# A change to a kernel

A Trainium2 kernel in raw Bass. Each change is traced through the code before it is run; then its result is given, and at the end why.

## The inputs

From the reference program:

~~~python
D_MODEL = 1024
BATCH = 1
SEQ = 256
DEPTH = 2
N_A_LAYERS = DEPTH // 2
N_B_LAYERS = DEPTH - N_A_LAYERS
N_DENSE = (DEPTH + 1) // 2
N_MOE = DEPTH // 2
D_RNN = D_MODEL
N_LRU_BLOCKS = 8
LRU_BW = D_RNN // N_LRU_BLOCKS
CONV_W = 4
LRU_C = 8.0
N_HEADS = 16
HEAD_DIM = 64
D_ATTN = N_HEADS * HEAD_DIM
Q_BLOCK = 128
D_FF = 2816
N_EXPERTS = 8
TOP_K = 2
D_EXP = 3584
EPS = 1e-6
kernel_name = "yoco_rglru_fox_moe_hybrid"
_drawn_inputs = setup_inputs
def setup_inputs(seed: int = 0) -> dict:
    key = jax.random.key(seed)
    ks = jax.random.split(key, 24)
    f32 = jnp.float32
    def nrm(k, shape, fan_in):
        return jax.random.normal(k, shape, f32) * (fan_in ** -0.5)
    x = jax.random.normal(ks[0], (BATCH, SEQ, D_MODEL), f32)
    norm_g = 1.0 + 0.02 * jax.random.normal(ks[1], (DEPTH, 2, D_MODEL), f32)
    lru_w_in = nrm(ks[2], (N_A_LAYERS, D_MODEL, 2 * D_RNN), D_MODEL)
    lru_conv_w = nrm(ks[3], (N_A_LAYERS, CONV_W, D_RNN), CONV_W)
    lru_conv_b = 0.02 * jax.random.normal(ks[4], (N_A_LAYERS, D_RNN), f32)
    lru_gate_w = nrm(ks[5], (N_A_LAYERS, 2, N_LRU_BLOCKS, LRU_BW, LRU_BW), LRU_BW)
    lru_gate_b = 0.1 * jax.random.normal(ks[6], (N_A_LAYERS, 2, D_RNN), f32)
    u = jax.random.uniform(ks[7], (N_A_LAYERS, D_RNN), f32, minval=0.9, maxval=0.999)
    s = u ** (1.0 / LRU_C)
    lru_lambda = jnp.log(s) - jnp.log1p(-s)
    lru_w_out = nrm(ks[8], (N_A_LAYERS, D_RNN, D_MODEL), D_RNN)
    kv_norm_g = 1.0 + 0.02 * jax.random.normal(ks[9], (D_MODEL,), f32)
    w_kvf = nrm(ks[10], (D_MODEL, 2 * D_ATTN + N_HEADS), D_MODEL)
    b_f = 3.0 + 0.5 * jax.random.normal(ks[11], (N_HEADS,), f32)
    fox_w_qg = nrm(ks[12], (N_B_LAYERS, D_MODEL, 2 * D_ATTN), D_MODEL)
    fox_w_o = nrm(ks[13], (N_B_LAYERS, D_ATTN, D_MODEL), D_ATTN)
    mlp_w_gu = nrm(ks[14], (N_DENSE, D_MODEL, 2 * D_FF), D_MODEL)
    mlp_w_down = nrm(ks[15], (N_DENSE, D_FF, D_MODEL), D_FF)
    moe_router = nrm(ks[16], (N_MOE, D_MODEL, N_EXPERTS), D_MODEL)
    moe_w_gu = nrm(ks[17], (N_MOE, N_EXPERTS, D_MODEL, 2 * D_EXP), D_MODEL)
    moe_w_down = nrm(ks[18], (N_MOE, N_EXPERTS, D_EXP, D_MODEL), D_EXP)
    final_norm_g = 1.0 + 0.02 * jax.random.normal(ks[19], (D_MODEL,), f32)
    return {"x": x, "norm_g": norm_g, "lru_w_in": lru_w_in, "lru_conv_w": lru_conv_w,
            "lru_conv_b": lru_conv_b, "lru_gate_w": lru_gate_w, "lru_gate_b": lru_gate_b,
            "lru_lambda": lru_lambda, "lru_w_out": lru_w_out, "kv_norm_g": kv_norm_g,
            "w_kvf": w_kvf, "b_f": b_f, "fox_w_qg": fox_w_qg, "fox_w_o": fox_w_o,
            "mlp_w_gu": mlp_w_gu, "mlp_w_down": mlp_w_down, "moe_router": moe_router,
            "moe_w_gu": moe_w_gu, "moe_w_down": moe_w_down, "final_norm_g": final_norm_g}
def setup_inputs(seed=0):
    import zlib
    import numpy as np
    out = dict(_drawn_inputs(seed))
    spreads = {}
    factors = {'kv_norm_g': 3.728, 'final_norm_g': 2.83}
    for name, (base, spread) in spreads.items():
        noise = np.random.default_rng([zlib.crc32(name.encode()), seed]).standard_normal(out[name].shape)
        drawn = base * np.exp(spread * noise) if base else spread * noise
        out[name] = __import__('jax').numpy.asarray(drawn.astype(out[name].dtype))
    for name, factor in factors.items():
        out[name] = (out[name] * factor).astype(out[name].dtype)
    return out
~~~

## The kernel

This version passes the check below. Parts that the changes do not touch are left out, as marked.

~~~python
from contextlib import ExitStack
import concourse.bass as bass
from concourse import mybir
P = 128
D = 1024
T = 256
NT = T // P
KD = D // P
NHEADS = 16
HD = D // NHEADS
D_FF = 2816
D_EXP = 3584
NE = 8
EPS = 1e-6
# ... lines 15 to 17 left out
UW = 2048
RAW = 6
SPL = 3
LEAD = SPL - 1
HALF = D // 2
PS = 4
NPH = NHEADS // 2
# ... lines 25 to 27 left out
U_V = U_FF + 3 * PAIRS
U_K, U_Q, U_G, U_O = U_V + 4, U_V + 8, U_V + 12, U_V + 16
U_MOE = U_O + 4
JU = 42
J6 = JU // RAW
NPAIR = 4
WIDE = 1024
# ... lines 35 to 45 left out
R_NORM, R_KVN, R_CB, R_CW, R_GB, R_LAM, R_END = 0, 32, 40, 48, 80, 96, 104
def yoco_kernel(nc, x_in, norm_g, lru_w_in, lru_conv_w, lru_conv_b, lru_gate_w, lru_gate_b, lru_lambda,
# ... lines 48 to 50 left out
    ALU, ACT, AX = mybir.AluOpType, mybir.ActivationFunctionType, mybir.AxisListType
    ctx = ExitStack()
    with ctx:
        def sb(name, shape, dt=f32, into=ctx):
            return into.enter_context(nc.sbuf_tensor(name, shape, dt))
        def sem(name):
            return ctx.enter_context(nc.semaphore(name))
        raw = sb("raw", [P, RAW, UW])
        w_hi = sb("w_hi", [P, SPL, UW], f32r)
        w_lo = sb("w_lo", [P, SPL, UW], f32r)
        act_hi = sb("act_hi", [P, KD, T], f32r)
        act_lo = sb("act_lo", [P, KD, T], f32r)
        alt_hi = sb("alt_hi", [P, KD, T], f32r)
        alt_lo = sb("alt_lo", [P, KD, T], f32r)
        x = sb("x", [P, NT, D])
        xs = sb("xs", [P, NT, D])
        ident = sb("ident", [P, P])
        ones = sb("ones", [P, T])
        upto = sb("upto", [P, P])
        before = sb("before", [P, P])
# ... lines 71 to 78 left out
        rt_g = sb("rt_g", [P, KD, NE])
# ... lines 80 to 84 left out
        neghalf = sb("neghalf", [P, NT])
# ... lines 86 to 91 left out
        route = sb("route", [P, 12, NT, NE])
        top8 = sb("top8", [P, NT, 8])
        rcol = sb("rcol", [P, 4, NT])
        top2 = sb("top2", [P, NT, 8])
        ms3 = sb("ms3", [P, 2, NT])
        rstd3 = sb("rstd3", [P, NT])
        slot0 = sb("slot0", [P, NT])
        pick = sb("pick", [P, 2, NT, NE])
        row_f = sb("row_f", [P, 4, 2, NT])
        row_i = sb("row_i", [P, 2, NT], i32)
        prod = sb("prod", [P, 2, NT, NE])
        gate_t = sb("gate_t", [P, 2, NT])
        first_row = sb("first_row", [P, NT, NE])
        zeros = sb("zeros", [P, D])
        njobs_f = sb("njobs_f", [P, 2])
# ... lines 107 to 119 left out
        with ExitStack() as att:
            k_T = sb("k_T", [P, KD, T], f32, att)
            q_T = sb("q_T", [P, KD, T], f32, att)
            v_sb = sb("v_sb", [P, NT, D], f32, att)
            f_s = sb("f_s", [NHEADS, 8, T], f32, att)
            c_neg = sb("c_neg", [P, T], f32r, att)
            c_sel = sb("c_sel", [P, NPH, P], f32r, att)
            prob = sb("prob", [P, PS, 3 * P], f32, att)
# ... lines 128 to 133 stand in the diff
            silu = sb("silu", [P, WIDE], f32, ffn)
            hid = sb("hid", [P, WIDE], f32, ffn)
            tok = sb("tok", [P, D], f32, ffn)
            y_sb = sb("y_sb", [P, D], f32, ffn)
            sel = sb("sel", [P, NT, P], f32r, ffn)
            sel_f = sb("sel_f", [P, NT, P], f32, ffn)
            sel_T = sb("sel_T", [P, T], f32r, ffn)
            gfin_bc = sb("gfin_bc", [P, D], f32, ffn)
            gmoe_bc = sb("gmoe_bc", [P, D], f32, ffn)
            xs_g = sb("xs_g", [P, NT, D], f32, ffn)
        banks2 = [ctx.enter_context(nc.psum_tensor(f"bank{2 * i}_{2 * i + 1}", [P, WIDE], f32)) for i in range(4)]
# ... lines 145 to 149 left out
        bank = [banks2[i // 2][:, (i % 2) * 512:(i % 2 + 1) * 512] for i in range(8)]
# ... lines 151 to 153 left out
        hi_done, lo_done, unit_used = sem("hi_done"), sem("lo_done"), sem("unit_used")
        x0_loaded, x1_loaded, rows_loaded, bf_loaded, gatew_loaded = (sem(n) for n in ("x0_loaded", "x1_loaded", "rows_loaded", "bf_loaded", "gatew_loaded"))
        first_hi, first_lo, rstd0_ready, msq0_ready = sem("first_hi"), sem("first_lo"), sem("rstd0_ready"), sem("msq0_ready")
        smallw_loaded, gfin_loaded, stored = (sem(n) for n in ("smallw_loaded", "gfin_loaded", "stored"))
        blank, consts = sem("blank"), sem("consts")
        rows_T, cols_ready = sem("rows_T"), sem("cols_ready")
        small_hi, small_lo = sem("small_hi"), sem("small_lo")
        lam_abs, lam_exp = sem("lam_abs"), sem("lam_exp")
        sq_act, sq_dve, msq_ready, rstd_ready, xs_ready = (sem(n) for n in ("sq_act", "sq_dve", "msq_ready", "rstd_ready", "xs_ready"))
        ms_ready, rms_ready, xs_act_ready, w_part, d_part, hT_done = (sem(n) for n in ("ms_ready", "rms_ready", "xs_act_ready", "w_part", "d_part", "hT_done"))
        norm_T, act_hi_done, act_lo_done = sem("norm_T"), sem("act_hi_done"), sem("act_lo_done")
        link_v = sem("link_v")
        tap_ready, xc_ready, gates_done, half_ready = (sem(n) for n in ("tap_ready", "xc_ready", "gates_done", "half_ready"))
        sig_done, loga_ready, decay_done, bx_done, sqrt_done, gelu_done = (sem(n) for n in ("sig_done", "loga_ready", "decay_done", "bx_done", "sqrt_done", "gelu_done"))
        yl_ready, alt_hi_done, alt_lo_done, x_added = (sem(n) for n in ("yl_ready", "alt_hi_done", "alt_lo_done", "x_added"))
        silu_done, h_done, hid_hi_done, hid_lo_done = (sem(n) for n in ("silu_done", "h_done", "hid_hi_done", "hid_lo_done"))
        f_done, f_abs, f_exp, c_blank, c_ready, c_hi_done, c_lo_done, c_sel_ready = (sem(n) for n in ("f_done", "f_abs", "f_exp", "c_blank", "c_ready", "c_hi_done", "c_lo_done", "c_sel_ready"))
        k_ready, v_ready, q_ready, tg_ready = (sem(n) for n in ("k_ready", "v_ready", "q_ready", "tg_ready"))
# ... lines 172 to 178 stand in the diff
        sell_built, sell_T, selT_ready, yhi_done, ylo_done, scattered = (sem(n) for n in ("sell_built", "sell_T", "selT_ready", "yhi_done", "ylo_done", "scattered"))
        y_back = [[sem(f"y_back{t}{c}") for c in range(2)] for t in range(NT)]
        e_silu, e_h, e_T, e_hid_hi, e_hid_lo = (sem(n) for n in ("e_silu", "e_h", "e_T", "e_hid_hi", "e_hid_lo"))
        x_final, out_ready = sem("x_final"), sem("out_ready")
        def cols256(w, c):
            return w.rearrange("(k p) n -> p k n", p=P)[:, :, bass.ds(c * 256, 256)]
        def square(w, col_half, k_half):
            return w.rearrange("(k p) n -> p k n", p=P)[:, 4 * k_half:4 * k_half + 4, HALF * col_half:HALF * col_half + HALF]
# ... lines 187 to 202 left out
        def _(sp):
            def load(u, n, width, src):
                if not (isinstance(n, int) and u + RAW * n < RAW):
                    sp.wait_ge(lo_done, units(u, n) - RAW + 1)
                dst = raw[:, u % RAW, :].rearrange("p (k n) -> p k n", n=width)
# ... lines 208 to 233 left out
            def expert_unit(e, k):
                for p in range(NPAIR):
                    n = GU_UNITS[p]
                    for at, part in ((G_AT[p], 0), (U_AT[p], D_EXP)):
                        if at <= k < at + n:
                            kt, width = (2, WIDE) if n == 4 else (4, 512)
                            lo = part + WIDE * p
# ... lines 241 to 259 left out
        def _(pool):
# ... lines 261 to 281 left out
            for t, (squared, ready) in enumerate(((sq_act, rstd0_ready), (sq_dve, rstd_ready))):
                pool.wait_ge(squared, 1)
                g.tensor_scalar(msq[:, 0, t:t + 1], ss[:, 0, t:t + 1], 1.0 / D, EPS, ALU.mult, ALU.add).then_inc(msq0_ready, 1)
                pool.wait_ge(msq0_ready, t + 1)
                g.tensor_tensor(rstd[:, 0, t:t + 1], msq[:, 0, t:t + 1], neghalf[:, 0:1], ALU.pow).then_inc(ready, 1)
            pool.dma_start(wf_raw[:], w_kvf.rearrange("(k p) n -> p k n", p=P)[:, :, 2 * D:]).then_inc(smallw_loaded, 16)
# ... lines 288 to 291 left out
            pool.wait_ge(unit_used, U_FF + 5)
            for b in range(ROWS // P):
                pool.dma_start(tok_rows[b * P:(b + 1) * P, :], zeros[:]).then_inc(tok_blank, 16)
            inverse_rms(2)
            pool.wait_ge(unit_used, U_K + 1)
            for b in range(ROWS // P):
                pool.dma_start(y_rows[b * P:(b + 1) * P, :], zeros[:]).then_inc(y_blank, 16)
# ... lines 299 to 313 stand in the diff
            pool.wait_ge(xsg_ready, NT)
            for t in range(NT):
                for c in range(2):
                    g.indirect_dma_start(out=tok_rows[:, :], out_offset=bass.IndirectOffsetOnAxis(ap=row_i[:, c, t:t + 1], axis=0),
                                         in_=xs_g[:, t, :], in_offset=None).then_inc(tok_sent, 16)
            pool.wait_ge(tok_sent, 4 * 16)
            pool.wait_ge(njobs_ready, 1)
            pair = pool.value_load(last_pair[0:1, 0:1], min_val=NE // 2 - 1, max_val=NE - 1)
            pool.wait_ge(y_stored, 32 * pair + 17)
            g.tensor_tensor(zeros[:, 0:2], neghalf[:], neghalf[:], ALU.add).then_inc(y_most_stored, 1)
# ... lines 324 to 334 left out
        def _(act):
            a = nc.scalar
            def split_hi(u, n=0):
                act.wait_ge(raw_full[u % RAW], raw_count(u, n))
                if not (isinstance(n, int) and u + RAW * n < SPL):
                    act.wait_ge(unit_used, units(u, n) - SPL + 1)
                a.activation(w_hi[:, u % SPL, :], raw[:, u % RAW, :], ACT.Copy).then_inc(hi_done, 1)
            def squares(n):
                a.activation(xs[:, 0, :], x[:, 0, :], ACT.Square, accum_out=ss[:, n, 0:1]).then_inc(sq_act, 1)
            def norm_hi(gain, hi):
                for c in range(KD):
                    if c % 2 == 0:
                        act.wait_ge(norm_T, c // 2 + 1)
                    a.activation(hi[:, c, :], bank[c // 2][:, (c % 2) * T:(c % 2 + 1) * T], ACT.Copy,
                                 scale=cols[:, gain + c:gain + c + 1]).then_inc(act_hi_done, 1)
            def block_hi(n, t, gain, hi):
                for c in range(KD):
                    if c % 2 == 0:
                        act.wait_ge(norm_T, 4 + 8 * (n - 1) + 4 * t + c // 2 + 1)
                    lo = (c % 2) * T + t * P
                    a.activation(hi[:, c, t * P:(t + 1) * P], bank[4 + c // 2][:, lo:lo + P], ACT.Copy,
                                 scale=cols[:, gain + c:gain + c + 1]).then_inc(act_hi_done, 1)
# ... lines 357 to 376 left out
            def last_tap(u):
                act.wait_ge(unit_used, u + 1)
                for f in range(2):
                    c = 2 * u + f
                    tap = R_CW + KD * (CONV_W - 1) + c
                    a.activation(xc[:, c, :], bank[4 + u][:, f * T:(f + 1) * T], ACT.Identity, scale=cols[:, tap:tap + 1],
                                 bias=cols[:, R_CB + c:R_CB + c + 1]).then_inc(tap_ready, 1)
            def gate_tanhs(j):
                act.wait_ge(half_ready, 1)
                for c in (2 * j, 2 * j + 1):
# ... lines 387 to 390 left out
                    a.activation(i_sb[:, j % 2, c % 2, :], bank[c % 4][:, T:2 * T], ACT.Tanh, scale=0.5,
                                 bias=half_gb[:, KD + c:KD + c + 1]).then_inc(sig_done, 1)
# ... lines 393 to 475 left out
            for k in range(1, 13):
                if k == 2:
                    act.wait_ge(act_lo_done, 5 * KD)
                    for c in range(KD):
                        a.activation(act_hi[:, c, :], bank[4 + c // 2][:, (c % 2) * T:(c % 2 + 1) * T], ACT.Copy,
                                     scale=cols[:, R_NORM + 2 * KD + c:R_NORM + 2 * KD + c + 1]).then_inc(act_hi_done, 1)
# ... lines 482 to 509 left out
            def exps(i):
                for e in range(2):
                    b = 2 * (i % 2) + e
                    act.wait_ge(s_ready, 2 * i + e + 1)
                    for t, cut in enumerate((slice(0, P), slice(P, 3 * P))):
                        a.activation(prob[:, b, cut], prob[:, b, cut], ACT.Exp, scale=-1.0, bias=negmax[:, b, t:t + 1],
                                     accum_out=psums[:, b, t:t + 1]).then_inc(p_exp, 1)
# ... lines 517 to 522 left out
            def heads_hi(i):
                act.wait_ge(o_ready, i + 1)
                a.activation(alt_hi[:, i, :], q_T[:, i, :], ACT.Copy, scale=0.5).then_inc(alt_hi_done, 1)
            for i in range(NPH):
# ... lines 527 to 532 left out
                if i % 2 == 0:
                    split_hi(U_G + 2 + i // 2)
            out_gate(NPH - 1)
            probs_T(NPH - 1)
            heads_hi(NPH - 2)
            split_hi(U_O + 2)
# ... lines 539 to 567 stand in the diff
                        act.wait_ge(gathered, c // 2 + 1)
                    a.activation(act_hi[:, c // 2, (c % 2) * P:(c % 2 + 1) * P], bank[4 + c // 2][:, (c % 2) * P:(c % 2 + 1) * P],
                                 ACT.Copy, scale=cols[:, R_NORM + 3 * KD + c:R_NORM + 3 * KD + c + 1]).then_inc(tok_hi_done, 1)
            def moe_hi(i, g):
                u, n = U_MOE + g, 2 * J6 * i
                act.wait_ge(raw_full[u % RAW], raw_count(u, n))
                act.wait_ge(unit_used, units(u, n) - MSPL + 1)
                if g == MLEAD:
                    act.wait_ge(gathered, KD // 2)
                a.activation(moe_slot(g)[0], raw[:, u % RAW, :], ACT.Copy).then_inc(hi_done, 1)
            def silu_pair(j, p):
                act.wait_ge(unit_used, U_MOE + JU * j + U_AT[p])
# ... lines 580 to 587 left out
            def expert_pair(i, final):
                a.activation(scrap[:], ident[:, 0:1], ACT.Silu)
                for b in range(2):
# ... lines 591 to 607 left out
                    act.wait_ge(unit_used, U_MOE + JU * j + JU)
                    if final_job:
                        for half in range(2):
                            a.activation(y_hi[:, HALF * half:HALF * half + HALF], bank[4 + half], ACT.Copy).then_inc(yhi_done, 1)
                    else:
                        act.wait_ge(y_stored, 16 * j + 1)
                        act.wait_ge(y_blank, 16 * (ROWS // P))
                        a.activation(y_sb[:], banks2[2][:], ACT.Copy).then_inc(y_free, 1)
                        act.wait_ge(y_free, j + 2)
# ... lines 617 to 625 stand in the diff
                expert_pair(i, False)
            expert_pair(pair, True)
            act.wait_ge(x_final, 1)
            squares(3)
        @block.vector
        def _(dve):
            v = nc.vector
            chain = [0]
            def link(ins):
                chain[0] += 1
                ins.then_inc(link_v, 1)
                dve.wait_ge(link_v, chain[0])
            def split_lo(u, n=0):
                dve.wait_ge(hi_done, units(u, n) + 1)
                v.tensor_tensor(w_lo[:, u % SPL, :], raw[:, u % RAW, :], w_hi[:, u % SPL, :].bitcast(f32),
                                ALU.subtract).then_inc(lo_done, 1)
# ... lines 642 to 659 left out
            def mean_square(n, t, part, so_far, into, count_sem=None):
                ins = v.tensor_tensor_reduce(out=xs[:, t, part], in0=x[:, t, part], in1=x[:, t, part], scale=1.0 / D, scalar=so_far,
# ... lines 662 to 680 left out
            def add_half(t, half):
                w = slice(HALF * half, HALF * half + HALF)
                v.tensor_tensor(x[:, t, w], x[:, t, w], bank[2 * half + t][:], ALU.add).then_inc(x_added, 1)
# ... lines 684 to 860 left out
            for k in range(1, 12):
# ... lines 862 to 864 left out
                if k in (3, 4):
                    e = k - 3
                    part = slice(64 * e, 64 * e + 64)
# ... lines 868 to 892 left out
            def maxima(i):
# ... lines 894 to 896 left out
                for e in range(2):
                    b = 2 * (i % 2) + e
                    for t, (cut, mask) in enumerate(((slice(0, P), mask2[:, P:2 * P]), (slice(P, 3 * P), mask2[:]))):
                        last = v.tensor_tensor_reduce(out=prob[:, b, cut], in0=mask, in1=bank[e][:, cut], scale=-1.0, scalar=3e38,
                                                      op0=ALU.add, op1=ALU.min, accum_out=negmax[:, b, t:t + 1])
                    last.then_inc(s_ready, 1)
            def norms(i):
                b = 2 * (i % 2)
                dve.wait_ge(p_exp, 4 * i + 4)
                link(v.reciprocal(pinv[:, b:b + 2, :], psums[:, b:b + 2, :]))
                for e in range(2):
# ... lines 908 to 917 stand in the diff
                v.scalar_tensor_tensor(out=q_T[:, i, :], in0=tg[:, i, :], scalar=1.0, in1=bank[4 + i % 2][:, 0:T],
                                       op0=ALU.add, op1=ALU.mult).then_inc(o_ready, 1)
            def heads_lo(i):
                dve.wait_ge(alt_hi_done, 4 + i + 1)
                v.scalar_tensor_tensor(out=alt_lo[:, i, :], in0=q_T[:, i, :], scalar=0.5, in1=alt_hi[:, i, :].bitcast(f32),
                                       op0=ALU.mult, op1=ALU.subtract).then_inc(alt_lo_done, 1)
            for i in range(NPH):
# ... lines 925 to 930 left out
                if i % 2 == 0:
                    split_lo(U_G + 2 + i // 2)
            gated_heads(NPH - 2)
            heads_lo(NPH - 2)
            gated_heads(NPH - 1)
            split_lo(U_O + 2)
            heads_lo(NPH - 1)
            split_lo(U_O + 1 + LEAD)
# ... lines 939 to 1011 stand in the diff
                    v.scalar_tensor_tensor(out=act_lo[part], in0=bank[4 + c // 2][:, (c % 2) * P:(c % 2 + 1) * P],
                                           scalar=cols[:, R_NORM + 3 * KD + c:R_NORM + 3 * KD + c + 1],
                                           in1=act_hi[part].bitcast(f32), op0=ALU.mult, op1=ALU.subtract).then_inc(tok_lo_done, 1)
            def moe_lo(i, g):
                u, n = U_MOE + g, 2 * J6 * i
                dve.wait_ge(hi_done, units(u, n) + 1)
                hi, lo = moe_slot(g)
                v.tensor_tensor(lo, raw[:, u % RAW, :], hi.bitcast(f32), ALU.subtract).then_inc(lo_done, 1)
            def hid_pair(j, p):
                dve.wait_ge(e_silu, NPAIR * j + p + 1)
                dve.wait_ge(unit_used, U_MOE + JU * j + U_AT[p] + GU_UNITS[p])
# ... lines 1023 to 1026 left out
            def hid_lo_pair(j, p):
                dve.wait_ge(e_hid_hi, NPAIR * j + p + 1)
                n = 256 * GU_UNITS[p]
                hi, lo = (hid3_hi, hid3_lo) if p == NPAIR - 1 else (hid_hi_1[:, 0:n], hid_lo_1[:, 0:n])
                v.tensor_tensor(lo, banks2[3][:, 0:n], hi.bitcast(f32), ALU.subtract).then_inc(e_hid_lo, 1)
            def expert_pair(i, final):
                for b in range(2):
                    j = 2 * i + b
                    final_job = final and b == 1
                    for k in range(JU):
# ... lines 1037 to 1050 left out
                        if k == TOK_AFTER + 1 and not final_job:
                            dve.wait_ge(tok_hi_done, KD + j + 1)
                            v.tensor_tensor(act_lo[:, 0:4, :].rearrange("p c n -> p (c n)"), banks2[0][:],
                                            act_hi[:, 0:4, :].rearrange("p c n -> p (c n)").bitcast(f32), ALU.subtract).then_inc(tok_lo_done, 1)
# ... lines 1055 to 1058 left out
                        if final_job and k in ADD_AT:
                            n = ADD_AT.index(k)
                            t, c = n // 2, n % 2
                            dve.wait_ge(y_back[t][c], 16)
                            v.scalar_tensor_tensor(out=x[:, t, :], in0=(xs, xs_g)[c][:, t, :], scalar=gate_t[:, c, t:t + 1], in1=x[:, t, :],
                                                   op0=ALU.mult, op1=ALU.add).then_inc(moe_added, 1)
# ... lines 1065 to 1070 stand in the diff
                for c in range(2):
                    last = v.tensor_tensor(prod[:, c, :, :], pick[:, c, :, :], both(GATE), ALU.mult)
                link(last)
                link(v.tensor_reduce(row_f[:, 1, :, :], prod[:], AX.X, ALU.add))
                for c in range(2):
                    last = v.tensor_tensor(gate_t[:, c, :], row_f[:, 1, c, :], rcol[:, 1, :], ALU.mult)
# ... lines 1077 to 1085 stand in the diff
            expert_pair(pair, True)
            for half in range(2):
                w = slice(HALF * half, HALF * half + HALF)
                dve.wait_ge(yhi_done, half + 1)
                v.tensor_tensor(y_lo[:, w], bank[4 + half], y_hi[:, w].bitcast(f32), ALU.subtract).then_inc(ylo_done, 1)
            for half in range(2):
                for t in range(NT):
                    w = slice(HALF * half, HALF * half + HALF)
# ... lines 1094 to 1106 left out
        def _(pe):
            t_ = nc.tensor
            def mm3(dst, l_hi, l_lo, r_hi, r_lo, start, stop):
                t_.matmul(dst, l_lo, r_hi, start=start, stop=False)
                t_.matmul(dst, l_hi, r_lo, start=False, stop=False)
                return t_.matmul(dst, l_hi, r_hi, start=False, stop=stop)
            def unit_ready(u, n=0):
                pe.wait_ge(lo_done, units(u, n) + 1)
            def stationary_unit(u, n, a_hi, a_lo, dst, first_count=None, between=None):
# ... lines 1116 to 1130 left out
                last.then_inc(unit_used, 1)
            def moving_unit(u, a_hi, a_lo, k_half, dst, before_k=None):
                unit_ready(u)
                for k in range(4):
                    kk = 4 * k_half + k
                    if before_k:
                        before_k(kk)
                    for t in range(NT):
                        w = slice(k * 512, k * 512 + 512)
# ... lines 1140 to 1158 stand in the diff
                    kk = 4 * k_half + k
                    if before_k:
                        before_k(kk)
                    if pause and k == 3:
                        pause()
                    w = slice(k * 512, k * 512 + 512)
                    last = mm3(dst[:], a_hi[:, kk, t * P:(t + 1) * P], a_lo[:, kk, t * P:(t + 1) * P],
                               w_hi[:, u % SPL, w], w_lo[:, u % SPL, w], kk == 0, kk == KD - 1)
                return last
            def keep_warm(n, b=7):
                for _ in range(n):
                    t_.matmul(bank[b][:, 0:T], ones[:, 0:P], ones[:], start=True, stop=True)
            def transpose_x():
                for t in range(NT):
                    pe.wait_ge(xs_ready, t + 1)
                    for c in range(KD):
                        dst = bank[c // 2][:, (c % 2) * T + t * P:(c % 2) * T + (t + 1) * P]
# ... lines 1176 to 1360 left out
                if i:
                    values(i - 1)
            transpose_probs(NPH - 1)
            heads_ready = lambda kk: pe.wait_ge(alt_lo_done, 4 + kk + 1)
            moving_unit(U_O, alt_hi, alt_lo, 0, bank[0:2], heads_ready)
# ... lines 1366 to 1374 stand in the diff
                    lo = HALF * half + P * c
# ... lines 1376 to 1426 stand in the diff
                kt = 2 if GU_UNITS[p] == 4 else 4
                width = 2048 // kt
                for k in range(kt):
                    kk = kt * i + k
                    s = (slice(None), kk // 2, slice((kk % 2) * P, (kk % 2 + 1) * P))
                    for half in range(width // 512):
                        w = slice(k * width + half * 512, k * width + half * 512 + 512)
                        last = mm3(dst[half], act_hi[s], act_lo[s], hi[:, w], lo[:, w], kk == 0, kk == KD - 1)
                last.then_inc(unit_used, 1)
            def expert_out(u, n, i, p):
                unit_ready(u, n)
                hi, lo = moe_slot(u - U_MOE)
# ... lines 1439 to 1460 left out
            def expert_pair(i, final):
                n = 2 * J6 * i
                for b in range(2):
                    j = 2 * i + b
                    final_job = final and b == 1
                    for k in range(JU):
# ... lines 1467 to 1488 left out
                        if k == TOK_AFTER and not final_job:
                            tokens_T(j)
                        if k == TOK_AFTER and final_job:
                            pe.wait_ge(sell_built, 1)
                            pe.wait_ge(e_silu, NPAIR * j + NPAIR)
# ... lines 1494 to 1500 stand in the diff
                expert_pair(i, False)
            expert_pair(pair, True)
            keep_warm(6, 6)
            for half in range(2):
                w = slice(HALF * half, HALF * half + HALF)
                pe.wait_ge(ylo_done, half + 1)
                pe.wait_ge(selT_ready, 1)
                for t in range(NT):
                    dst = bank[2 * t + half]
                    t_.matmul(dst, sel_T[:, t * P:(t + 1) * P], y_lo[:, w], start=True, stop=False)
                    t_.matmul(dst, sel_T[:, t * P:(t + 1) * P], y_hi[:, w], start=False, stop=True).then_inc(scattered, 1)
# ... lines 1512 to 1528 left out
~~~

## The check

Each version is built for the chip and then run in the instruction-level simulator with its race detector on. The run must end, and the outputs must be finite and agree with the reference within bounds. A version can fail by a data race, a semaphore race, a deadlock, NaN or inf, wrong values, a read of memory that it has not written, or a refusal by the build. The simulator fills memory that was never written with NaN and refuses most reads of bytes that still belong to an earlier tile.

## Change 1, to the kernel above

~~~diff
--- before.py
+++ after.py
@@ -128,6 +128,8 @@
             prob_T = sb("prob_T", [P, 2, 3 * P], f32, att)
         tg = th
         x_T = k_T
+        half_of = lambda a, lo: a[:, lo:lo + 4, :].rearrange("p c n -> p (c n)")
+        src_hi, src_lo = (half_of(act_hi, 4), half_of(alt_hi, 0)), (half_of(act_lo, 4), half_of(alt_lo, 0))
         with ExitStack() as ffn:
             hid_hi = sb("hid_hi", [P, 2, 512], f32r, ffn)
             hid_lo = sb("hid_lo", [P, 2, 512], f32r, ffn)
@@ -172,7 +174,7 @@
         s_done, s_ready, p_exp, p_norm, pt_done, pt_ready, pv_done, o_ready, g_done = (sem(n) for n in ("s_done", "s_ready", "p_exp", "p_norm", "pt_done", "pt_ready", "pv_done", "o_ready", "g_done"))
         logits_done, o_part, v1_ready, e_ready, mask_ready, rank_done, njobs_ready = (sem(n) for n in ("logits_done", "o_part", "v1_ready", "e_ready", "mask_ready", "rank_done", "njobs_ready"))
         xs_hi_done, src_ready = sem("xs_hi_done"), sem("src_ready")
-        sq3_act, sq3_dve, rstd3_ready, xT_done, xT_copied, xg_ready = (sem(n) for n in ("sq3_act", "sq3_dve", "rstd3_ready", "xT_done", "xT_copied", "xg_ready"))
+        sq3_dve, rstd3_ready, xT_done, xT_copied, total_done, ranks_copied, pool_link = (sem(n) for n in ("sq3_dve", "rstd3_ready", "xT_done", "xT_copied", "total_done", "ranks_copied", "pool_link"))
         sel_built, gathered, tok_hi_done, tok_lo_done = (sem(n) for n in ("sel_built", "gathered", "tok_hi_done", "tok_lo_done"))
         zeros_ready, tok_blank, y_blank, gmoe_loaded, xsg_ready, rows_ready, tok_sent = (sem(n) for n in ("zeros_ready", "tok_blank", "y_blank", "gmoe_loaded", "xsg_ready", "rows_ready", "tok_sent"))
         tok_loaded, tok_T, y_free, y_stored, y_most_stored, moe_added = (sem(n) for n in ("tok_loaded", "tok_T", "y_free", "y_stored", "y_most_stored", "moe_added"))
@@ -299,15 +301,30 @@
             pool.wait_ge(s_done, NPH)
             pool.dma_start(gmoe_bc[:], norm_g[1, 1].partition_broadcast(P)).then_inc(gmoe_loaded, 16)
             pool.dma_start(gfin_bc[:], final_norm_g.partition_broadcast(P)).then_inc(gfin_loaded, 16)
-            pool.wait_ge(gmoe_loaded, 16)
-            for half in range(2):
-                w = slice(HALF * half, HALF * half + HALF)
-                for t in range(NT):
-                    pool.wait_ge(x_added, 9 + 2 * half + t)
-                    if half:
-                        pool.wait_ge(sq3_dve, t + 1)
-                        g.tensor_tensor(rstd3[:, t:t + 1], ms3[:, 1, t:t + 1], neghalf[:, 0:1], ALU.pow).then_inc(rstd3_ready, 1)
-                    g.tensor_tensor(xs_g[:, t, w], x[:, t, w], gmoe_bc[:, w], ALU.mult).then_inc(xg_ready, 1)
+            for t in range(NT):
+                pool.wait_ge(sq3_dve, t + 1)
+                g.tensor_tensor(rstd3[:, t:t + 1], ms3[:, 1, t:t + 1], neghalf[:, 0:1], ALU.pow).then_inc(rstd3_ready, 1)
+            steps = [0]
+            def then(ins):
+                steps[0] += 1
+                ins.then_inc(pool_link, 1)
+                pool.wait_ge(pool_link, steps[0])
+            pool.wait_ge(ranks_copied, 1)
+            mask, rank, spill, slot = (route[:, n, :, :] for n in (3, 2, 8, 9))
+            for c in range(2):
+                last = g.tensor_scalar(pick[:, c, :, :], prod[:, 0, :, :], float(c + 1), None, ALU.is_equal)
+            g.tensor_scalar(spill, rank, float(P), float(P * (NE - 1)), ALU.is_ge, ALU.mult)
+            then(g.tensor_tensor(slot, first_row[:], rank, ALU.add))
+            for c in range(2):
+                g.tensor_tensor(pick[:, c, :, :], pick[:, c, :, :], mask, ALU.mult)
+            then(g.tensor_tensor(slot, slot, spill, ALU.add))
+            for c in range(2):
+                last = g.tensor_tensor(prod[:, c, :, :], pick[:, c, :, :], slot, ALU.mult)
+            then(last)
+            for n in (4, 2):
+                then(g.tensor_tensor(prod[:, :, :, 0:n], prod[:, :, :, 0:n], prod[:, :, :, n:2 * n], ALU.add))
+            then(g.tensor_tensor(row_f[:, 0, :, :].rearrange("p c (t o) -> p c t o", o=1), prod[:, :, :, 0:1], prod[:, :, :, 1:2], ALU.add))
+            g.tensor_copy(row_i[:], row_f[:, 0, :, :]).then_inc(rows_ready, 1)
             g.memset(y_sb[:, 0:1], 0.0).then_inc(y_stored, 1)
             pool.wait_ge(tok_blank, 16 * (ROWS // P))
             pool.wait_ge(rows_ready, 1)
@@ -539,29 +556,21 @@
             heads_hi(NPH - 1)
             split_hi(U_O + 1 + LEAD)
             split_hi(U_O + 2 + LEAD)
-            def square_half(t):
-                act.wait_ge(x_added, 9 + t)
-                a.activation(xs[:, t, 0:HALF], x[:, t, 0:HALF], ACT.Square, scale=1.0 / 32, accum_out=ms3[:, 0, t:t + 1]).then_inc(sq3_act, 1)
             def copy_xT(t, half):
-                act.wait_ge(xT_done, 2 * half + t + 1)
+                act.wait_ge(xT_done, 2 * t + half + 1)
                 a.activation(x_T[:, 4 * half:4 * half + 4, t * P:(t + 1) * P], bank[6 + t][:].rearrange("p (c n) -> p c n", c=4),
                              ACT.Copy).then_inc(xT_copied, 1)
             def source_hi(t):
                 act.wait_ge(rstd3_ready, t + 1)
-                a.activation(alt_hi[:].rearrange("p c n -> p (c n)")[:, t * D:(t + 1) * D], x[:, t, :], ACT.Copy,
+                a.activation(src_hi[t], x[:, t, :], ACT.Copy,
                              scale=rstd3[:, t:t + 1]).then_inc(xs_hi_done, 1)
-            square_half(0)
-            split_hi(U_O + 3 + LEAD)
-            square_half(1)
             copy_xT(0, 0)
-            copy_xT(1, 0)
             copy_xT(0, 1)
             source_hi(0)
+            split_hi(U_O + 3 + LEAD)
+            copy_xT(1, 0)
             copy_xT(1, 1)
             source_hi(1)
-            act.wait_ge(v1_ready, 1)
-            for t in range(NT):
-                a.activation(route[:, 5, t, :], route[:, 0, t, :], ACT.Exp, bias=rcol[:, 0, t:t + 1]).then_inc(e_ready, 1)
             def tokens_hi():
                 for c in range(KD):
                     if c % 2 == 0:
@@ -617,9 +626,9 @@
                         act.dma_start(y_rows[bass.ds(P * j, P), :], y_sb[:]).then_inc(y_stored, 16)
             split_hi(U_MOE + 2)
             tokens_hi()
+            act.wait_ge(v1_ready, 1)
             for t in range(NT):
-                act.wait_ge(xg_ready, 3 + t)
-                a.activation(xs_g[:, t, :], xs_g[:, t, :], ACT.Copy, scale=rstd3[:, t:t + 1]).then_inc(xsg_ready, 1)
+                a.activation(route[:, 5, t, :], route[:, 0, t, :], ACT.Exp, bias=rcol[:, 0, t:t + 1]).then_inc(e_ready, 1)
             act.wait_ge(njobs_ready, 1)
             pair = act.value_load(last_pair[0:1, 0:1], min_val=NE // 2 - 1, max_val=NE - 1)
             with act.Fori(0, pair) as i:
@@ -908,10 +917,9 @@
                     for t, cut in enumerate((slice(0, P), slice(P, 3 * P))):
                         last = v.tensor_scalar(prob[:, b + e, cut], prob[:, b + e, cut], pinv[:, b + e, t:t + 1], None, ALU.mult)
                 last.then_inc(p_norm, 1)
-            def square_rest(t):
-                dve.wait_ge(x_added, 11 + t)
-                v.tensor_tensor_reduce(out=xs[:, t, HALF:], in0=x[:, t, HALF:], in1=x[:, t, HALF:], scale=1.0 / D, scalar=ms3[:, 0, t:t + 1],
-                                       op0=ALU.mult, op1=ALU.add, accum_out=ms3[:, 1, t:t + 1]).then_inc(sq3_dve, 1)
+            def square_part(t, part, so_far, into):
+                v.tensor_tensor_reduce(out=xs[:, t, part], in0=x[:, t, part], in1=x[:, t, part], scale=1.0 / D, scalar=so_far,
+                                       op0=ALU.mult, op1=ALU.add, accum_out=into).then_inc(sq3_dve, 1)
             def gated_heads(i):
                 dve.wait_ge(pv_done, i + 1)
                 dve.wait_ge(tg_ready, i + 1)
@@ -939,73 +947,73 @@
             split_lo(U_O + 2 + LEAD)
             dve.wait_ge(o_part, 1)
             add_half(0, 0)
-            dve.wait_ge(unit_used, U_O + 3)
-            add_half(1, 0)
-            split_lo(U_O + 3 + LEAD)
             dve.wait_ge(o_part, 2)
             add_half(0, 1)
-            dve.wait_ge(sq3_act, 2)
-            link(v.tensor_scalar(ms3[:, 0, :], ms3[:, 0, :], EPS, None, ALU.add))
-            square_rest(0)
-            dve.wait_ge(unit_used, U_O + 4)
-            add_half(1, 1)
-            square_rest(1)
+            dve.wait_ge(x_added, 10)
+            square_part(0, slice(0, D), EPS, ms3[:, 1, 0:1])
             LOG, REST, EQ, MASK, INC, EXP, GATE, OFF, SPILL, SLOT = range(10)
             both = lambda n: route[:, n, :, :]
             def source_lo(t):
                 dve.wait_ge(xs_hi_done, t + 1)
-                flat = lambda a: a[:].rearrange("p c n -> p (c n)")[:, t * D:(t + 1) * D]
-                v.scalar_tensor_tensor(out=flat(alt_lo), in0=x[:, t, :], scalar=rstd3[:, t:t + 1], in1=flat(alt_hi).bitcast(f32),
+                v.scalar_tensor_tensor(out=src_lo[t], in0=x[:, t, :], scalar=rstd3[:, t:t + 1], in1=src_hi[t].bitcast(f32),
                                        op0=ALU.mult, op1=ALU.subtract).then_inc(src_ready, 1)
             def choose_two(t):
                 dve.wait_ge(logits_done, t + 1)
                 dve.wait_ge(rstd3_ready, t + 1)
-                link(v.tensor_scalar(route[:, LOG, t, :], bank[4 + t][:, 0:NE], rstd3[:, t:t + 1], None, ALU.mult))
+                link(v.tensor_scalar(route[:, LOG, t, :], bank[2 - t][:, 0:NE], rstd3[:, t:t + 1], None, ALU.mult))
                 link(v.max(top8[:, t, :], route[:, LOG, t, :]))
                 link(v.tensor_copy(top2[:, t, 0:2], top8[:, t, 0:2]))
                 link(v.match_replace(route[:, REST, t, :], top2[:, t, :], route[:, LOG, t, :], -3e38))
                 v.tensor_tensor(route[:, MASK, t, :], route[:, LOG, t, :], route[:, REST, t, :], ALU.not_equal).then_inc(mask_ready, 1)
-            rank_ps = banks2[1][:].rearrange("p (t n) -> p t n", t=NT)[:, :, 0:NE]
+            rank_ps = (bank[0][:, 0:NE], bank[2][:, 0:NE])
             rank = both(EQ)
             def first_expert(t):
                 dve.wait_ge(rank_done, t + 1)
-                link(v.tensor_tensor(slot0[:, t:t + 1], route[:, OFF, t, 0:1], rank_ps[:, t, 0:1], ALU.add))
+                link(v.tensor_tensor(slot0[:, t:t + 1], route[:, OFF, t, 0:1], rank_ps[t][:, 0:1], ALU.add))
                 v.tensor_scalar(sel[:, t, :], iota[:], slot0[:, t:t + 1], None, ALU.is_equal).then_inc(sel_built, 1)
-            source_lo(0)
-            for t in range(NT):
-                choose_two(t)
+            def offsets(t):
                 dve.wait_ge(mask_ready, t + 1)
                 link(v.tensor_scalar(route[:, OFF, t, :], route[:, MASK, t, :], 1000.0, -1000.0, ALU.mult, ALU.add))
+            def token_row(t):
+                dve.wait_ge(rstd3_ready, t + 1)
+                dve.wait_ge(gmoe_loaded, 16)
+                v.scalar_tensor_tensor(out=xs_g[:, t, :], in0=x[:, t, :], scalar=rstd3[:, t:t + 1], in1=gmoe_bc[:],
+                                       op0=ALU.mult, op1=ALU.mult).then_inc(xsg_ready, 1)
+            token_row(0)
+            dve.wait_ge(unit_used, U_O + 3)
+            add_half(1, 0)
+            dve.wait_ge(x_added, 11)
+            square_part(1, slice(0, HALF), EPS, ms3[:, 0, 1:2])
+            choose_two(0)
+            offsets(0)
+            source_lo(0)
             first_expert(0)
+            dve.wait_ge(unit_used, U_O + 4)
+            add_half(1, 1)
+            dve.wait_ge(x_added, 12)
+            dve.wait_ge(sq3_dve, 2)
+            square_part(1, slice(HALF, D), ms3[:, 0, 1:2], ms3[:, 1, 1:2])
+            choose_two(1)
+            offsets(1)
             source_lo(1)
             first_expert(1)
-            v.tensor_copy(rank, rank_ps)
-            link(v.tensor_reduce(njobs_f[:, 0:1], bank[1][:, 0:NE], AX.X, ALU.max))
-            v.tensor_scalar(rcol[:, 0, :], top8[:, :, 0], -1.0, None, ALU.mult).then_inc(v1_ready, 1)
+            v.tensor_copy(route[:, EQ, 0, :], rank_ps[0])
+            v.tensor_copy(route[:, EQ, 1, :], rank_ps[1])
+            dve.wait_ge(total_done, 1)
+            link(v.tensor_reduce(njobs_f[:, 0:1], bank[3][:, 0:NE], AX.X, ALU.max))
             link(v.tensor_scalar(njobs_f[:, 1:2], njobs_f[:, 0:1], float(P), float(NE // 2), ALU.is_gt, ALU.mult))
             v.tensor_scalar(last_pair[:], njobs_f[:, 1:2], float(NE // 2 - 1), None, ALU.add).then_inc(njobs_ready, 1)
-            def token_rows():
-                for t in range(NT):
-                    last = v.tensor_tensor_scan(prod[:, 0, t, :], ones[:, 0:NE], route[:, MASK, t, :], 0.0, ALU.mult, ALU.add)
-                link(last)
-                for c in range(2):
-                    last = v.scalar_tensor_tensor(out=pick[:, c, :, :], in0=prod[:, 0, :, :], scalar=float(c + 1), in1=both(MASK),
-                                                  op0=ALU.is_equal, op1=ALU.mult)
-                link(last)
-                v.tensor_scalar(route[:, SPILL, :, :], rank, float(P), float(P * (NE - 1)), ALU.is_ge, ALU.mult)
-                link(v.tensor_tensor(route[:, SLOT, :, :], first_row[:], rank, ALU.add))
-                link(v.tensor_tensor(route[:, SLOT, :, :], route[:, SLOT, :, :], route[:, SPILL, :, :], ALU.add))
-                for c in range(2):
-                    last = v.tensor_tensor(prod[:, c, :, :], pick[:, c, :, :], route[:, SLOT, :, :], ALU.mult)
-                link(last)
-                link(v.tensor_reduce(row_f[:, 0, :, :], prod[:], AX.X, ALU.add))
-                v.tensor_copy(row_i[:], row_f[:, 0, :, :]).then_inc(rows_ready, 1)
+            v.tensor_scalar(rcol[:, 0, :], top8[:, :, 0], -1.0, None, ALU.mult).then_inc(v1_ready, 1)
+            for t in range(NT):
+                last = v.tensor_tensor_scan(prod[:, 0, t, :], ones[:, 0:NE], route[:, MASK, t, :], 0.0, ALU.mult, ALU.add)
+            last.then_inc(ranks_copied, 1)
+            def last_slots():
                 link(v.tensor_tensor(slot_l[:].rearrange("p (t o) -> p t o", o=1), route[:, OFF, :, NE - 1:NE], rank[:, :, NE - 1:NE], ALU.add))
                 link(v.scalar_tensor_tensor(out=slot_l[:], in0=njobs_f[:, 1:2].to_broadcast([P, NT]), scalar=-float(2 * P // NE), in1=slot_l[:],
                                             op0=ALU.mult, op1=ALU.add))
                 v.memset(pinv[:, 0, 0:1], 0.0).then_inc(y_free, 1)
-            def tokens_lo():
-                for c in range(KD):
+            def tokens_lo(chunks):
+                for c in chunks:
                     if c % 2 == 0:
                         dve.wait_ge(tok_hi_done, c + 2)
                     part = (slice(None), c // 2, slice((c % 2) * P, (c % 2 + 1) * P))
@@ -1065,6 +1073,7 @@
                             dve.wait_ge(moe_added, n + 1)
             def expert_gates():
                 dve.wait_ge(e_ready, 2)
+                dve.wait_ge(rows_ready, 1)
                 link(v.tensor_tensor(both(GATE), both(EXP), both(MASK), ALU.mult))
                 link(v.tensor_reduce(rcol[:, 3, :], both(GATE), AX.X, ALU.add))
                 link(v.reciprocal(rcol[:, 1, :], rcol[:, 3, :]))
@@ -1077,9 +1086,12 @@
                 link(last)
                 link(v.tensor_tensor(gate_l[:].rearrange("p (t o) -> p t o", o=1), route[:, GATE, :, NE - 1:NE],
                                      rcol[:, 1, :].rearrange("p (t o) -> p t o", o=1), ALU.mult))
-            tokens_lo()
+            tokens_lo(range(0, 4))
+            split_lo(U_MOE + 1)
+            tokens_lo(range(4, 8))
             split_lo(U_MOE + 2)
-            token_rows()
+            last_slots()
+            token_row(1)
             pair = dve.value_load(last_pair[0:1, 0:1], min_val=NE // 2 - 1, max_val=NE - 1)
             with dve.Fori(0, pair) as i:
                 expert_pair(i, False)
@@ -1140,19 +1152,6 @@
                         last = mm3(dst[t][:], a_hi[:, kk, t * P:(t + 1) * P], a_lo[:, kk, t * P:(t + 1) * P],
                                    w_hi[:, u % SPL, w], w_lo[:, u % SPL, w], kk == 0, kk == KD - 1)
                 last.then_inc(unit_used, 1)
-            def moving_unit_by_t(u, a_hi, a_lo, k_half, dst, half_done, before_k=None, between=None):
-                unit_ready(u)
-                for t in range(NT):
-                    if t and between:
-                        between()
-                    for k in range(4):
-                        kk = 4 * k_half + k
-                        if before_k and t == 0:
-                            before_k(kk)
-                        w = slice(k * 512, k * 512 + 512)
-                        last = mm3(dst[t][:], a_hi[:, kk, t * P:(t + 1) * P], a_lo[:, kk, t * P:(t + 1) * P],
-                                   w_hi[:, u % SPL, w], w_lo[:, u % SPL, w], kk == 0, kk == KD - 1)
-                    last.then_inc(unit_used if t else half_done, 1)
             def moving_part(u, t, a_hi, a_lo, k_half, dst, before_k=None, pause=None):
                 unit_ready(u)
                 for k in range(4):
@@ -1366,9 +1365,9 @@
             values(NPH - 1)
             moving_unit(U_O + 1, alt_hi, alt_lo, 0, bank[2:4])
             def transpose_half(t, half):
-                pe.wait_ge(x_added, 9 + 2 * half + t)
+                pe.wait_ge(x_added, 9 + 2 * t + half)
                 if half:
-                    pe.wait_ge(xT_copied, t + 1)
+                    pe.wait_ge(xT_copied, 2 * t + 1)
                 else:
                     pe.wait_ge(tg_ready, NPH - 1 + t)
                 for c in range(4):
@@ -1376,51 +1375,50 @@
                     last = t_.transpose(bank[6 + t][:, c * P:(c + 1) * P], x[:, t, lo:lo + P], ident[:])
                 last.then_inc(xT_done, 1)
             def router_half(t, half):
-                pe.wait_ge(xT_copied, 2 * half + t + 1)
+                pe.wait_ge(xT_copied, 2 * t + half + 1)
                 for c in range(4 * half, 4 * half + 4):
-                    last = t_.matmul(bank[4 + t][:, 0:NE], x_T[:, c, t * P:(t + 1) * P], rt_g[:, c, :], start=c == 0, stop=c == KD - 1)
+                    last = t_.matmul(bank[2 - t][:, 0:NE], x_T[:, c, t * P:(t + 1) * P], rt_g[:, c, :], start=c == 0, stop=c == KD - 1)
                 if half:
                     last.then_inc(logits_done, 1)
-            def first_halves():
-                transpose_half(0, 0)
+            m0, m1 = route[:, 3, 0, :], route[:, 3, 1, :]
+            def rank_of_block0():
                 transpose_half(1, 0)
-            moving_unit_by_t(U_O + 2, alt_hi, alt_lo, 1, bank[0:2], o_part, heads_ready)
-            moving_unit_by_t(U_O + 3, alt_hi, alt_lo, 1, bank[2:4], o_part, None, first_halves)
-            pe.wait_ge(o_ready, NPH)
-            transpose_half(0, 1)
+                pe.wait_ge(mask_ready, 1)
+                t_.matmul(bank[0][:, 0:NE], before[:], m0, start=True, stop=True).then_inc(rank_done, 1)
+                t_.matmul(bank[2][:, 0:NE], ones[:, 0:P], m0, start=True, stop=False)
+            moving_part(U_O + 2, 0, alt_hi, alt_lo, 1, bank[0], heads_ready).then_inc(o_part, 1)
+            moving_part(U_O + 3, 0, alt_hi, alt_lo, 1, bank[2]).then_inc(o_part, 1)
+            transpose_half(0, 0)
+            moving_part(U_O + 2, 1, alt_hi, alt_lo, 1, bank[1], None, lambda: transpose_half(0, 1)).then_inc(unit_used, 1)
             router_half(0, 0)
+            router_half(0, 1)
+            moving_part(U_O + 3, 1, alt_hi, alt_lo, 1, bank[3], None, rank_of_block0).then_inc(unit_used, 1)
+            router_half(1, 0)
             transpose_half(1, 1)
-            router_half(1, 0)
-            router_half(0, 1)
+            def source(c, t):
+                dst = bank[4 + c // 2][:, (c % 2) * P:(c % 2 + 1) * P]
+                w = slice(c * P, (c + 1) * P)
+                t_.matmul(dst, src_lo[t][:, w], sel[:, t, :], start=t == 0, stop=False)
+                return t_.matmul(dst, src_hi[t][:, w], sel[:, t, :], start=False, stop=t == NT - 1)
+            pe.wait_ge(src_ready, 1)
+            pe.wait_ge(sel_built, 1)
+            for c in (0, 2, 4):
+                source(c, 0)
+            keep_warm(1, 3)
             router_half(1, 1)
+            keep_warm(3, 3)
+            pe.wait_ge(mask_ready, 2)
+            t_.matmul(bank[2][:, 0:NE], before[:], m1, start=False, stop=True).then_inc(rank_done, 1)
+            t_.matmul(bank[3][:, 0:NE], ones[:, 0:P], m0, start=True, stop=False)
+            t_.matmul(bank[3][:, 0:NE], ones[:, 0:P], m1, start=False, stop=True).then_inc(total_done, 1)
             keep_warm(2, 0)
-            m0, m1 = route[:, 3, 0, :], route[:, 3, 1, :]
-            pe.wait_ge(mask_ready, 1)
-            t_.matmul(bank[2][:, 0:NE], before[:], m0, start=True, stop=True).then_inc(rank_done, 1)
-            t_.matmul(bank[3][:, 0:NE], ones[:, 0:P], m0, start=True, stop=False)
-            t_.matmul(bank[1][:, 0:NE], ones[:, 0:P], m0, start=True, stop=False)
-            keep_warm(1, 0)
-            pe.wait_ge(mask_ready, 2)
-            t_.matmul(bank[3][:, 0:NE], before[:], m1, start=False, stop=True)
-            t_.matmul(bank[1][:, 0:NE], ones[:, 0:P], m1, start=False, stop=True).then_inc(rank_done, 1)
-            src_hi = alt_hi[:].rearrange("p c n -> p (c n)")
-            src_lo = alt_lo[:].rearrange("p c n -> p (c n)")
-            def gather():
-                def source(c, t):
-                    dst = bank[4 + c // 2][:, (c % 2) * P:(c % 2 + 1) * P]
-                    w = slice(t * D + c * P, t * D + (c + 1) * P)
-                    t_.matmul(dst, src_lo[:, w], sel[:, t, :], start=t == 0, stop=False)
-                    return t_.matmul(dst, src_hi[:, w], sel[:, t, :], start=False, stop=t == NT - 1)
-                pe.wait_ge(src_ready, 1)
-                pe.wait_ge(sel_built, 1)
-                for c in range(0, KD, 2):
-                    source(c, 0)
-                pe.wait_ge(src_ready, 2)
-                pe.wait_ge(sel_built, 2)
-                for c in range(0, KD, 2):
-                    source(c, 1)
-                    source(c + 1, 0)
-                    source(c + 1, 1).then_inc(gathered, 1)
+            pe.wait_ge(src_ready, 2)
+            pe.wait_ge(sel_built, 2)
+            source(6, 0)
+            for c in range(0, KD, 2):
+                source(c, 1)
+                source(c + 1, 0)
+                source(c + 1, 1).then_inc(gathered, 1)
             def expert_in(u, n, i, p, dst):
                 unit_ready(u, n)
                 hi, lo = moe_slot(u - U_MOE)
@@ -1494,7 +1492,6 @@
                             for t in range(NT):
                                 last = t_.transpose(bank[0][:, t * P:(t + 1) * P], sel_f[:, t, :], ident[:])
                             last.then_inc(sell_T, 1)
-            gather()
             pe.wait_ge(njobs_ready, 1)
             pair = pe.value_load(last_pair[0:1, 0:1], min_val=NE // 2 - 1, max_val=NE - 1)
             with pe.Fori(0, pair) as i:
~~~

### Trace

1. Hunks in order.
   - New `src_hi`/`src_lo`: block 0 lives in act chunks 4..7, block 1 in alt chunks 0..3.
   - Semaphores: `sq3_act` and `xg_ready` go; `total_done`, `ranks_copied` and `pool_link` come.
   - Pool: token-row scaling leaves; `rstd3` moves into a plain loop, and slot arithmetic on `prod`, `pick`, `route`, `row_f`, `row_i` arrives.
   - ACT: the `square_half` calls go, the `copy_xT` order becomes block-major, and the gate exps move after `tokens_hi`.
   - DVE: `square_part` runs three times; `add_half`, `choose_two`, `first_expert` and `token_row` are interleaved; `rank_ps` becomes banks 0 and 2.
   - PE: `moving_part` per block; logits in banks 2 and 1, ranks in banks 0 and 2, total in bank 3; the gather is inlined.

2. Is `src_hi[0]` overwriting operands still in use? Chunks 4..7 of `act_hi` are written by `source_hi(0)` after `rstd3_ready` 1. That follows `sq3_dve` 1, `x_added` 10 and `o_part` 2, which is late in the O projection. `tokens_hi` writes `act_hi[:, c // 2]`, which is chunks 0..3 only, so the two are disjoint. Block 1 uses alt chunks 0..3, read last by units `U_O` and `U_O + 1`, which precede both `o_part` increments on PE. `moe_slot` is left out, so its aliasing cannot be checked; `gathered` still reaches 4.

3. Transpose counts. `add_half` order is (0,0), (0,1), (1,0), (1,1), giving `x_added` 9, 10, 11, 12. `transpose_half(t, half)` waits for `9 + 2 * t + half`: 9, 10, 11, 12. PE issues (0,0), (0,1), (1,0), (1,1), so `xT_done` is 1..4, and `copy_xT` waits for `2 * t + half + 1` in that order. The counts match. No cycle appears: `x_added` 10 needs `o_part` 2, issued before the first transpose.

4. `sq3_dve` by hand. Every `square_part` ends in `.then_inc(sq3_dve, 1)`.
   - Call 1: block 0, whole row, into `ms3[:, 1, 0:1]`; count 1.
   - Call 2: block 1, first half, into `ms3[:, 0, 1:2]`; count 2.
   - Call 3: block 1, second half, seeded by `ms3[:, 0, 1:2]`, into `ms3[:, 1, 1:2]`; count 3.

   Pool waits with `pool.wait_ge(sq3_dve, t + 1)`: 1 for t=0, 2 for t=1. At t=1 it reads `ms3[:, 1, t:t + 1]`, the cell that call 3 writes. Does another wait hold Pool back? The loop contains only this wait. The removed Pool loop waited for `x_added` 11 and 12, and those waits left with it.

5. Can call 3 still precede count 2? It is issued after `dve.wait_ge(sq3_dve, 2)`, so it always comes later. Between calls 2 and 3 DVE runs `choose_two(0)`, `offsets(0)`, `source_lo(0)`, `first_expert(0)` and waits for `unit_used` `U_O + 4`. Nothing in that stretch waits for `rstd3_ready` 2, so the Pool read and the DVE write of `ms3[:, 1, 1]` have no order in either direction. Semaphores are the only synchronisation between engines, as the Trainium skill's architecture page states. No printed line writes the cell earlier, so Pool would normally read NaN fill, and `rstd3` of block 1 would become NaN.

6. PSUM banks. Logits of block 0 go to bank 2, whose earlier content is read by `add_half(0, 1)`; `transpose_half(0, 1)` waits for `x_added` 10 before `router_half(0, 0)`. Block 1's logits go to bank 1, closed by `x_added` 11 in `transpose_half(1, 0)`. Rank 0 goes to bank 0 after `x_added` 9, and `keep_warm(1, 3)` follows `x_added` 12. The `start=True` into bank 2 follows `mask_ready` 1, after the logits were read.

7. Does rank 0 survive in bank 0? `rank_done` 1 lets `first_expert(0)` read column 0 of `bank[0][:, 0:NE]`. DVE reads it again in `v.tensor_copy(route[:, EQ, 0, :], rank_ps[0])`, after `first_expert(1)` and so after `rank_done` 2. PE, directly after the `total_done` matmul, issues `keep_warm(2, 0)`, which writes `bank[b][:, 0:T]`: bank 0, columns 0..255, including the eight rank columns. The next PE waits, `src_ready` 2 and `sel_built` 2, come after that write and precede the DVE copy in any case. Nothing orders the overwrite with the copy. The PSUM page of the Trainium skill says a TensorE write and a VectorE read in one bank and quadrant at once collide; even without overlap, the rank could become 128. This is a second unordered pair.

8. Remaining Pool arithmetic. `ranks_copied` follows the EQ copies and the scans on DVE. The `then` waits order both slot adds, the `pick`·`mask` products and the three folds 4, 2, 1. The final `row_f` to `row_i` copy follows the last `then`. All operands are SBUF, so the ban on PSUM for GpSimd is met.

9. `expert_gates` reuses `prod` and `pick`, and the new `dve.wait_ge(rows_ready, 1)` places it after Pool's last step. `token_row` waits for `gmoe_loaded` 16 and increments `xsg_ready` to 2, which Pool awaits as `NT`. The exps wait for `v1_ready`, set after `rcol[:, 0, :]` is written.

10. Weighing. Two unordered pairs stand on the printed lines: `ms3[:, 1, 1]` between Pool and DVE, and bank 0 between `keep_warm(2, 0)` and the DVE rank copy. The first is met earlier and on every schedule. Its symptom could surface as NaN if values are checked at the Pool `pow` itself, but the root and both pairs are unsynchronised accesses. The forecast is a data race, with NaN as the nearest alternative.

Verdict before the run: it fails with a data race (chance of passing: 3 in 100).

### Result

The version read memory that it had not written, or went out of bounds.

~~~text
RuntimeError: Attempt to read data for sbuf tensor ms3 (id: 44) accessed memory that's uninitialized
~~~

## Trying a fix

Steps 4 and 5 found this fault: Pool waits for `sq3_dve` 2 but reads the `ms3` cell written by the call that makes 3, hence the message's uninitialized `ms3`. The wait must ask for 1, then 3. Step 7's bank 0 overwrite needs another warm-up bank.

~~~diff
--- before.py
+++ after.py
@@ -303,5 +303,5 @@
             pool.dma_start(gfin_bc[:], final_norm_g.partition_broadcast(P)).then_inc(gfin_loaded, 16)
             for t in range(NT):
-                pool.wait_ge(sq3_dve, t + 1)
+                pool.wait_ge(sq3_dve, 2 * t + 1)
                 g.tensor_tensor(rstd3[:, t:t + 1], ms3[:, 1, t:t + 1], neghalf[:, 0:1], ALU.pow).then_inc(rstd3_ready, 1)
             steps = [0]
@@ -1412,5 +1412,5 @@
             t_.matmul(bank[3][:, 0:NE], ones[:, 0:P], m0, start=True, stop=False)
             t_.matmul(bank[3][:, 0:NE], ones[:, 0:P], m1, start=False, stop=True).then_inc(total_done, 1)
-            keep_warm(2, 0)
+            keep_warm(2, 1)
             pe.wait_ge(src_ready, 2)
             pe.wait_ge(sel_built, 2)
~~~

Count 3 follows the write of `ms3[:, 1, 1:2]`, and DVE reaches that call without needing `rstd3_ready` 2, so no cycle appears. Bank 1's last reader is `choose_two(1)`, closed by `mask_ready` 2 before the warm-up; bank 0 then keeps its ranks until `njobs_ready`. The main risk is a fault in left-out lines, such as `moe_slot` storage that overlaps the new source chunks. A pass is likely. Chance of passing: 83 in 100.

The patched version passed the check.

The run confirms that the patched version passes the check; it was not run on a chip. The patch cures the fault with no more order than the `pow` of each block needs, since 1 and 3 are the counts of the calls that write its two inputs. It gives up no part of the change: both warm-up matmuls stay. Both hunks ran together, so the bank 0 hunk rests on the code alone.

## Why change 1 failed

The rule comes from the check: a read of memory that the version has not written is a failure. A counting wait protects a cell only if the counted increments include that of the instruction that writes the cell, or of one ordered after it; otherwise some other chain must order the write before the read.

In the passing kernel `t + 1` was right, because `square_rest` incremented `sq3_dve` once per block, with the write of `ms3[:, 1, t:t + 1]`.

For bank 0 the rule is that PE may write into the bank only after the last read of its ranks. Before the change DVE read the ranks from `banks2[1]`, which is banks 2 and 3, so the same `keep_warm(2, 0)` touched no rank.

A chip would meet the `ms3` fault too (not run). The Trainium skill says engines synchronise only through semaphores, so `pow` could take stale bytes, and block 1's `rstd3` could then be wrong.

The trace in hindsight. Steps 4 and 5 reached the cause, and their counts 1, 2, 3 stand. Step 5 then took the consequence to be that "Pool would normally read NaN fill, and `rstd3` of block 1 would become NaN". The check also lists a read of unwritten memory as a failure in itself, and the simulator stopped at the read, before any NaN spread.

Step 10 chose "a data race". Step 5 held the deciding facts: no printed line writes the cell earlier, and call 3 waits for `unit_used` at `U_O + 4` after count 2 is out. A read before the cell's first write pointed to a read of unwritten memory, which neither the verdict nor its nearest alternative, NaN, named.

Step 7's second fault does not show in the failing run, which stopped at the first. It rests on the printed lines, and the patched version lacks it.

To carry over. When a reduction is split into more calls that share one counting semaphore, recount which call brings each waited value and which cell it writes. If that cell has no earlier writer and the read can come before the write, an unwritten read belongs in the forecast beside a race; it is the likelier report where, as here, the writer is held back by further waits.
